# A change to a kernel

A Trainium2 kernel in raw Bass. Each change is traced through the code before it is run; then its result is given, and at the end why.

## The inputs

From the reference program:

~~~python
D_MODEL = 1024
BATCH = 1
SEQ = 512
DEPTH = 1
D_RNN = 1024
N_RNN_BLOCKS = 8
RNN_BLOCK = D_RNN // N_RNN_BLOCKS
CONV_WIDTH = 4
LRU_C = 8.0
HEAD_DIM = 64
N_Q_HEADS = 16
N_KV_HEADS = 4
Q_PER_KV = N_Q_HEADS // N_KV_HEADS
D_ATTN = N_Q_HEADS * HEAD_DIM
D_KV = N_KV_HEADS * HEAD_DIM
WINDOW = 128
BLOCK = 128
ROPE_DIM = HEAD_DIM // 4
ROPE_THETA = 500000.0
NORM_EPS = 1e-6
OFF_RNN_X = 0
OFF_RNN_G = OFF_RNN_X + D_RNN
OFF_Q = OFF_RNN_G + D_RNN
OFF_K = OFF_Q + D_ATTN
OFF_V = OFF_K + D_KV
OFF_ATTN_G = OFF_V + D_KV
OFF_MERGE_R = OFF_ATTN_G + D_ATTN
OFF_MERGE_A = OFF_MERGE_R + D_MODEL
D_IN = OFF_MERGE_A + D_MODEL
DEPTH_2 = 2
N_MIXERS = 2
N_HEADS = 16
GROUP = N_HEADS // N_KV_HEADS
IDX_HEADS = 8
IDX_DIM = 64
TOPK_MAX = 256
Q_BLOCK = 128
ROPE_THETA_2 = 10000.0
CONV_WIDTH_2 = 3
FFN_HIDDEN = int(math.ceil(8 * D_MODEL / 3 / 256) * 256)
N_A = (DEPTH_2 + 1) // 2
N_B = DEPTH_2 // 2
Q_COLS = N_HEADS * HEAD_DIM
K_COLS = N_KV_HEADS * HEAD_DIM
KI_COLS = IDX_DIM
def setup_inputs(seed=0):
    out = dict(first_inputs(seed))
    for name, value in second_inputs(seed + 1).items():
        if name != "x":
            out[name + "_2"] = value
    return out
def setup_inputs(seed=0):
    import zlib
    import numpy as np
    out = dict(_drawn_inputs(seed))
    spreads = {}
    factors = {'norm_g': 7.012,
     'conv_b': 3.225,
     'lru_b_a': 8.0,
     'lru_b_x': 8.0,
     'attn_sinks': 8.0,
     'norm1_g_2': 4.044,
     'norm2_g_2': 6.439,
     'attn_q_norm_g_2': 8.0,
     'attn_k_norm_g_2': 8.0,
     'idx_k_ln_g_2': 8.0,
     'idx_k_ln_b_2': 8.0}
    for name, (base, spread) in spreads.items():
        noise = np.random.default_rng([zlib.crc32(name.encode()), seed]).standard_normal(out[name].shape)
        drawn = base * np.exp(spread * noise) if base else spread * noise
        out[name] = __import__('jax').numpy.asarray(drawn.astype(out[name].dtype))
    for name, factor in factors.items():
        out[name] = (out[name] * factor).astype(out[name].dtype)
    return out
~~~

## The kernel

This version passes the check below. Parts that the changes do not touch are left out, as marked.

~~~python
from contextlib import ExitStack, contextmanager
import math
import numpy as np
import concourse.bass as bass
from concourse import mybir
F32 = mybir.dt.float32
F32R = mybir.dt.float32r
I32 = mybir.dt.int32
ACT = mybir.ActivationFunctionType
ALU = mybir.AluOpType
AXX = mybir.AxisListType.X
P = 128
S = 512
KC = 8
NB = S // P
BIG = KC * S
HD = 64
NKV = 4
TILE = KC * P
HALF = TILE // 2
# ... lines 21 to 35 left out
PRM = {}
# ... lines 37 to 46 left out
        at, n = CST[name]
# ... lines 48 to 112 left out
T_AO2 = T_QKV2 + 17
T_FFN0 = T_AO2 + 8
# ... lines 115 to 129 left out
        self.bank = t0 % 2
# ... lines 131 to 136 left out
    def up(self, instruction, by=1):
# ... lines 138 to 155 left out
def build(nc, x, stream, ada, crow, lru_w, prm, cst, rope1, pos, out):
    with ExitStack() as ctx:
        base = (nc.sbuf_base + 31) // 32 * 32
        cursor = [base]
        def at(name, cols, where=None, dt=F32):
# ... lines 161 to 167 left out
        H_hi = at("H_hi", BIG, unit[1], F32R)
# ... lines 169 to 177 left out
        I = at("I", BIG, unit[6])
# ... lines 179 to 197 left out
        W_hi = at("W_hi", 4 * HALF, dt=F32R)
        W_lo = at("W_lo", 4 * HALF, dt=F32R)
# ... lines 200 to 241 left out
        ps = [ctx.enter_context(nc.psum_tensor(f"bank{b}", [P, S], F32)) for b in range(8)]
# ... lines 243 to 250 left out
        hi_done, lo_done, used = sem("hi_done"), sem("lo_done"), sem("used")
# ... lines 252 to 271 left out
        qcol_mm, kd_across = sem("qcol_mm"), sem("kd_across")
        head_var, head_pow = sem("head_var"), sem("head_pow")
# ... lines 274 to 288 left out
        def pr(name, j=0, n=1):
            a, _ = PRM[name]
            return PR[:, ds(j + a, n)]
        def ch(t, j, n=S):
            return t[:, ds(j * S, n)]
# ... lines 294 to 303 left out
        STEPS = att_steps(1) + att_steps(2)
        PT_COUNT = [0]
        for _, _, ks in STEPS:
# ... lines 307 to 309 left out
        def _(sp):
            def raw(tile, waits=True):
                if waits:
                    sp.wait_ge(lo_done, (tile.n - 3) * 2)
# ... lines 314 to 378 left out
        def _(pe):
            def linear(tile, hi, lo, chunks=KC, first=None, between=None, own=True):
                dst = ps[tile.bank][:]
                free = tile.uses if own else tile.uses - 1
                if not (isinstance(free, int) and free == 0):
                    pe.wait_ge(bank_free[tile.bank], free)
                for half in range(2):
                    sl = (2 * tile.slot + half) % 4
                    pe.wait_ge(lo_done, tile.n * 2 + (half + 1))
                    ks = range(4 * half, min(4 * half + 4, chunks))
                    for k in ks:
                        if first is not None:
                            pe.wait_ge(*first(k))
                        c = sl * HALF + (k % 4) * P
                        wh, wl = W_hi[:, c:c + P], W_lo[:, c:c + P]
                        pe.matmul(dst, wh, ch(hi, k), start=(k == 0), stop=False)
                        pe.matmul(dst, wh, ch(lo, k), start=False, stop=False)
                        mm = pe.matmul(dst, wl, ch(hi, k), start=False, stop=(k == chunks - 1))
                        if k == ks[-1]:
                            mm.then_inc(used, 1)
                        if between is not None:
                            between(k)
            def values(tile, between=None):
                nxt = tile.next()
                pe.wait_ge(bank_free[tile.bank], tile.uses)
                pe.wait_ge(bank_free[nxt.bank], nxt.uses)
                hi2, lo2 = (t[:, :].rearrange("p (t c) -> p t c", t=2) for t in (W_hi, W_lo))
                for k in range(KC):
                    if k % 4 == 0:
                        pe.wait_ge(lo_done, nxt.n * 2 + (k // 4 + 1))
                    c = (k // 4) * HALF + (k % 4) * P
                    wh, wl = hi2[:, :, c:c + P], lo2[:, :, c:c + P]
                    for n in range(NB):
                        dst = ps[n // 2][:, (n % 2) * 256:(n % 2 + 1) * 256].rearrange("p (t c) -> p t c", t=2)
                        hh, hl = (t[:, k * S + n * P:k * S + (n + 1) * P] for t in (H_hi, H_lo))
                        pe.matmul(dst, hh, wh, start=(k == 0 and n % 2 == 0), stop=False, skip_group_check=True)
                        pe.matmul(dst, hh, wl, start=False, stop=False, skip_group_check=True)
                        mm = pe.matmul(dst, hl, wh, start=False, stop=(k == KC - 1), skip_group_check=True)
                    if k % 4 == 3:
                        mm.then_inc(used, 1 if k == 3 else 3)
                    if between is not None:
                        between(k)
            def linear_pair(t0, idx, bank=PAIR_BANK):
                a, b = Tile(t0), Tile(t0 + 1)
                if b.uses:
                    pe.wait_ge(bank_free[b.bank], b.uses)
                for k in range(KC):
                    if k % 4 == 0:
                        pe.wait_ge(lo_done, b.n * 2 + k // 4 + 1)
                    pe.wait_ge(h_hi_done, 8 * idx + k + 1)
                    at = [((2 * tile.slot + k // 4) % 4) * HALF + (k % 4) * P for tile in (a, b)]
                    for dst, c in zip((ps[bank], ps[b.bank]), at):
                        pe.matmul(dst[:], W_hi[:, c:c + P], ch(H_hi, k), start=(k == 0), stop=False)
                        pe.matmul(dst[:], W_lo[:, c:c + P], ch(H_hi, k), start=False, stop=False)
                    pe.wait_ge(h_lo_done, 8 * idx + k + 1)
                    mm = pe.matmul(ps[bank][:], W_hi[:, at[0]:at[0] + P], ch(H_lo, k), start=False, stop=(k == 7))
                    if k % 4 == 3:
                        mm.then_inc(used, 1)
                    mm = pe.matmul(ps[b.bank][:], W_hi[:, at[1]:at[1] + P], ch(H_lo, k), start=False, stop=(k == 7))
                mm.then_inc(used, 2)
            def square_sums(z, parts, last, need=None):
                pe.wait_ge(*(need or ((sq_done, 8 * z + 8) if last else (ss_step, 8 * z + 8 - len(parts)))))
                for i, squares in enumerate(parts):
                    for n in range(NB):
                        c = 4 * i + n
                        mm = pe.matmul(ps[4][:, c:c + 1], squares[:, n * P:(n + 1) * P], cs("sel_all"),
                                       start=(c == 0 and not last), stop=(last and n == NB - 1), skip_group_check=True)
                if last:
                    mm.then_inc(stat_mm, 1)
            def stat_rows(at_col, bank):
                for n in range(NB):
                    mm = pe.transpose(ps[bank][:, n * P:(n + 1) * P],
                                      VC[:, at_col + n:at_col + n + 1].to_broadcast([P, P]), cs("ident"))
                return mm
            def busy(n, tile):
                if tile is None:
                    pe.wait_ge(ones_done, 1)
                    w, moving = YA_hi[:, 0:P], YA_hi[:, 0:S]
                else:
                    pe.wait_ge(lo_done, tile.n * 2 + 1)
                    at = 2 * tile.slot % 4 * HALF
# ... lines 460 to 465 stand in the diff
                if tile is not None:
                    busy(5, tile)
                square_sums(z, (ch(SQ, 1),), True, need)
                busy(4, tile)
                pe.wait_ge(rinv_done, z + 1)
                stat_rows((z % 2) * 24 + 16, 2).then_inc(stat_mm, 1)
                busy(5, tile)
            def gates(i):
                j = U_ORDER[i]
                pe.wait_ge(u_done, i + 1)
                if i:
                    pe.wait_ge(gate_out, 2 * i)
                else:
                    pe.wait_ge(lru_in, 16)
                pe.matmul(ps[3][:], LW[:, j * P:(j + 1) * P], ch(U, j), start=True, stop=True)
                pe.matmul(ps[4][:], LW[:, (KC + j) * P:(KC + j + 1) * P], ch(U, j),
                          start=True, stop=True).then_inc(gate_mm, 1)
            def qk(s, heads=range(4)):
                g, n, keys = STEPS[s]
                w = len(keys) * P
                for h in heads:
                    m = 4 * (s - 16) + h
                    half, chunk = h % 2, 2 * g + h // 2
                    if s < 16:
                        dst = ps[2 + half][:, (h // 2) * 256:(h // 2) * 256 + w]
                        if s and h == 0:
                            pe.wait_ge(ttr_done, 4 * s)
                    else:
                        dst = ps[QK_BANK(s, h)][:, 0:w]
                        if s > 16:
                            pe.wait_ge(ttr_done, 64 + m - (3 if m < 51 else 2))
                    rows = slice(64 * half, 64 * half + 64)
                    k0 = KD_AT(g, half) + keys[0] * P
                    mm = pe.matmul(dst, Q[rows, chunk * S + n * P:chunk * S + (n + 1) * P],
                                   KD[rows, k0:k0 + w],
                                   start=True, stop=True)
                    mm.then_inc(qk_mm, 1)
            def spread(s):
                pe.wait_ge(recip_done, s - 15)
                if s > 16:
                    pe.wait_ge(yt_out, s - 16)
                for h in range(4):
                    odd, c = h % 2, (s % 2) * 24 + 16 + h
                    mm = pe.matmul(ps[6][odd * HD:(odd + 1) * HD, (2 + h // 2) * P:(3 + h // 2) * P],
                                   SM[:, c:c + 1].to_broadcast([P, HD]), cs("ident"), start=True, stop=True)
                mm.then_inc(spread_mm, 1)
            def turn_probs(s):
                g, n, keys = STEPS[s]
                w = len(keys) * P
                SB, width = (SB1, 2 * P) if s < 16 else (SB2, S)
                banks = PT_BANKS[s // 16]
                if s < 16:
                    pe.wait_ge(norm_done, 4 * s + 4)
                else:
                    pe.wait_ge(exp_done, 5 * 16 + 4 * (s - 15))
                if s:
                    pe.wait_ge(pt_out, PT_COUNT[s])
                for c in range(len(keys)):
                    if c == min(2, len(keys) - 1) and 16 <= s < 28:
                        spread(s)
                    for h in range(4):
                        src = (s % 2) * 4 * width + h * w + c * P
                        to = (h % 2 * 2 + h // 2) * P
                        mm = pe.transpose(ps[banks[c]][:, to:to + P], SB[:, src:src + P], cs("ident"))
                    mm.then_inc(pt_mm, 1)
            def pv(s):
                g, n, keys = STEPS[s]
                PT = PT1 if s < 16 else PT2
                if 0 < s <= 16:
                    pe.wait_ge(yy_done, s)
                elif s > 16:
                    pe.wait_ge(yt_out, s - 16)
                if s >= 16:
                    pe.wait_ge(spread_out, s - 15)
                for c, kb in enumerate(keys):
                    if s < 31:
                        pe.wait_ge(pt_out, PT_COUNT[s] + c + 1)
                    else:
                        pe.wait_ge((pt_out, pt_last)[c % 2], (PT_COUNT[s], 0)[c % 2] + c // 2 + 1)
                    at_col = kb * 2 * P + V_ORDER[s // 16][g] * HD
                    for odd in range(2):
                        mm = pe.matmul(ps[6][odd * HD:(odd + 1) * HD, 0:2 * P], V[:, at_col:at_col + HD],
                                       PT[:, c * S + odd * 2 * P:c * S + (odd + 1) * 2 * P],
                                       start=(c == 0), stop=(c == len(keys) - 1))
                mm.then_inc(pv_mm, 1)
            busy(30, None)
            pe.wait_ge(consts_in, 16)
            square_sums(0, (SS,), False, (ss_step, 6))
            norm_stat(0, None, (ss_step, 7))
            linear_pair(T_U, 0, 5)
            for t in range(T_U + 2, T_Q):
                linear(Tile(t), H_hi, H_lo, own=t > 2)
                gates(t - 2)
            linear(Tile(T_Q), H_hi, H_lo, between=lambda k: gates(6 + k // 4) if k in (1, 5) else None)
# ... lines 560 to 565 stand in the diff
            qk(1)
            linear(Tile(T_GA + 1), H_hi, H_lo)
            def filler(t, kind, j):
                if kind == "R":
                    linear(Tile(t), YR_hi, YR_lo, first=(lambda k: (a_lo_done, k + 1)) if j == 0 else None)
                else:
                    linear(Tile(t), H_hi, H_lo)
            for s in range(16):
                pair = FILL[s] if s < len(FILL) else []
                if pair:
                    filler(T_FILL + 2 * s, *pair[0])
                turn_probs(s)
                if s < 14:
                    qk(s + 2)
                if pair:
                    filler(T_FILL + 2 * s + 1, *pair[1])
                if s == 0:
                    pe.wait_ge(v_done, 2)
                pv(s)
            def ma_body(i):
                for q in range(4):
                    tile = Tile(T_MA + q, i)
                    if q % 2 == 0:
                        linear(tile, H_hi, H_lo)
                    else:
                        linear(tile, YA_hi, YA_lo,
                               first=(lambda k: (y_lo_done, 16)) if q == 1 and isinstance(i, int) else None)
            ma_body(0)
            with pe.Fori(1, 4) as i:
                ma_body(i)
            for q in range(8):
                linear(Tile(T_WO + q), MG_hi, MG_lo,
                       first=(lambda k: (a_lo_done, 16 - 8 + k + 1)) if q == 0 else None,
                       between=(lambda k: square_sums(2, (SS, SSG), False) if k == 5 else None) if q == 7 else None)
            busy(5, Tile(T_QKV2))
            square_sums(2, (ch(SQ, 0), ch(SQ, 1)), True)
            busy(6, Tile(T_QKV2))
            pe.wait_ge(rinv_done, 3)
            stat_rows(44, 2).then_inc(stat_mm, 1)
            stat_rows(40, 6).then_inc(stat_mm, 2)
            busy(3, Tile(T_QKV2))
            def head_columns(squares, at_col, bank):
                for n in range(NB):
                    mm = pe.matmul(ps[bank][:, at_col + 2 * n:at_col + 2 * n + 2], squares[:, n * P:(n + 1) * P],
                                   cs("sel_head"), start=True, stop=True)
                return mm
            def head_rows(i):
                pe.wait_ge(krinv, i + 1)
                pe.wait_ge(krow_used, i)
                for n in range(NB):
                    for k in range(2):
                        c = 24 * i + 8 + 2 * n + k
                        mm = pe.matmul(ps[2][k * 64:(k + 1) * 64, n * P:(n + 1) * P],
                                       VK[:, c:c + 1].to_broadcast([P, 64]), cs("ident"), start=True, stop=True)
                mm.then_inc(krow_mm, 1)
            def rot2(i):
                pe.wait_ge(head_in, i + 1)
                pe.wait_ge(rope_done, 10 + i)
                pe.matmul(ps[1 if i == 13 else 3][:], cs("rot2"), ch(QN, (i + 1) % 3), start=True, stop=True).then_inc(rot_mm, 1)
            def index(n, k):
                if k % 2 == 0:
                    return
                chunk = k // 2
                if n == 1 and chunk == 0:
                    pe.wait_ge(wi_done, 2)
                    pe.wait_ge(ki_done, 1)
                if n == 1:
                    pe.wait_ge(rope_done, 10 + chunk + 1)
                for h in (2 * chunk, 2 * chunk + 1):
                    u = IDX_UNIT(n, h)
                    if u >= 2 and (n > 1 or chunk % 2 == 0):
                        pe.wait_ge(relu_done, u - 1)
                    rows, w = slice(64 * (h % 2), 64 * (h % 2) + 64), (n + 1) * P
                    at_col = (chunk % 2) * w if n == 1 else 0
                    mm = pe.matmul(ps[(5, 7)[h % 2]][:, at_col:at_col + w],
                                   QI[rows, chunk * S + n * P:chunk * S + (n + 1) * P],
                                   KI[rows, 0:w], start=True, stop=True)
                    if n > 1 or chunk % 2 == 1:
                        mm.then_inc(idx_mm, 1)
            def in_qi1(k):
# ... lines 646 to 648 left out
                    pe.wait_ge(wi_done, 1)
                    for n in range(NB):
                        mm = pe.transpose(ps[5][:, n * 8:(n + 1) * 8], WIS[64:72, n * P:(n + 1) * P],
                                          CS[64:72, CST["ident"][0] + 64:CST["ident"][0] + 72])
                    mm.then_inc(wi_mm, 1)
                    rot2(0)
                if k == 6:
                    pe.wait_ge(ki_sq, 1)
                    head_columns(ch(SQ, 0), 0, 4).then_inc(kcol_mm, 1)
            def in_qi2(k):
                if k == 3:
                    rot2(1)
                if k == 5:
                    head_rows(0)
            def in_qi3(k):
                if k == 3:
                    pe.wait_ge(ki_normed, 1)
                    pe.matmul(ps[7][:], cs("rot2"), ch(QR, 1), start=True, stop=True).then_inc(ki_rot, 1)
                if k == 5:
                    rot2(2)
            def in_k0(k):
                if k == 3:
                    rot2(3)
            def in_k1(k):
                if k == 2:
                    pe.wait_ge(head_sq, 1)
                    pe.wait_ge(krinv, 1)
                    head_columns(ch(SQ, 0), 8, 4).then_inc(kcol_mm, 1)
                if k == 3:
                    rot2(4)
                if k < 7:
                    index(1, k)
            def in_values(k):
                if k == 1:
                    pe.wait_ge(head_sq, 2)
                    pe.wait_ge(krinv, 2)
                    head_columns(ch(SQ, 1), 16, 4).then_inc(kcol_mm, 1)
                if k == 2:
                    head_rows(1)
                if k == 3:
                    rot2(5)
                index(2, k)
            def in_q(c):
                def body(k):
                    if c < 4 and k == 5:
                        index(3, 2 * c + 1)
                    if c:
                        if k == 2:
                            query_columns(c - 1)
                        if k == 3:
                            rot2(6 + c - 1)
                    if c == 7 and k == 5:
                        pe.wait_ge(kd_across, 64)
                        pe.wait_ge(krow_used, 3)
                        pe.wait_ge(relu_done, IDX_UNITS)
                        qk(16, (0, 1, 2))
                return body
            def query_columns(c):
                pe.wait_ge(head_sq, 3 + c)
                if c == 0:
                    pe.wait_ge(krinv, 3)
                if c == 7:
                    pe.wait_ge(head_var, 4)
                head_columns(ch(SQ, c % 2), 24 + 8 * c if c < 4 else 8 * c,
                             4 if c < 4 or c == 7 else 6).then_inc(qcol_mm, 1)
            linear_pair(T_QKV2, 1)
            for c, body in enumerate((in_qi1, in_qi2, in_qi3, in_k0, in_k1)):
                linear(Tile(T_QKV2 + 2 + c), H_hi, H_lo, between=body, own=c > 0)
            index(1, 7)
            values(Tile(T_QKV2 + 7), between=in_values)
            head_rows(2)
            for c in range(8):
                if c == 5:
                    pe.wait_ge(x_new, 16)
                linear(Tile(T_QKV2 + 9 + c), H_hi, H_lo, between=in_q(c))
            pe.wait_ge(rope_done, 10 + 13)
            qk(16, (3,))
            qk(17, (0, 1))
            pe.wait_ge(bank_free[0], Tile(T_AO2 + T_AO2 % 2).uses)
            pe.wait_ge(bank_free[1], Tile(T_AO2 + 1 - T_AO2 % 2).uses)
# ... lines 729 to 739 stand in the diff
                    pe.wait_ge(head_var, 5)
                if s < 26:
                    qk(s + 2)
                turn_probs(s)
                if s > 27:
                    spread(s)
                if 26 <= s < 30:
                    qk(s + 2)
            pv(31)
            pe.wait_ge(pt_out, PT_COUNT[31] + 2)
            pe.wait_ge(pt_last, 2)
            for q in range(8):
                linear(Tile(T_AO2 + q), YA_hi, YA2_lo, first=(lambda k: (y_lo_done, 32)) if q == 0 else None,
                       between=early_sums(3) if q == 7 else None)
            norm_stat(3, Tile(T_FFN0))
            def segment(t0, bodies, hi, lo, chunks=KC, first=None, pair=None, sums=None):
                def body(i, f, s=None):
                    for q in range(4):
                        linear(Tile(t0 + q, i), hi, lo, chunks, first=f if q == 0 else None,
                               between=early_sums(s) if q == 3 and s is not None else None)
                if pair is not None:
                    linear_pair(t0, pair)
                    linear(Tile(t0 + 2), hi, lo, own=False)
                    linear(Tile(t0 + 3), hi, lo)
                else:
                    body(0, first)
                if sums is not None:
                    body(1, None, sums)
                    return
                if bodies > 1:
                    with pe.Fori(1, bodies) as i:
                        body(i, None)
            def ffn(t_first, layer, idx, pairs0):
                for kind, t0, bodies, _ in ffn_parts(t_first, layer):
                    if kind[0] == "gu":
                        segment(t0, bodies, H_hi, H_lo, pair=idx if kind[1] == 0 else None)
                    else:
                        g = kind[1]
                        need = pairs0 + sum(FFN_GROUPS[:g])
                        segment(t0, bodies, A_hi[g % 2], A_lo[g % 2], FFN_GROUPS[g],
                                first=lambda k, need=need: (a_lo_done, need + k + 1),
                                sums=4 if layer == 0 and g == 2 else None)
            ffn(T_FFN0, 0, 2, 16)
            norm_stat(4, Tile(T_CONV))
            segment(T_CONV, 4, H_hi, H_lo, pair=3)
            segment(T_CONVB, 2, H_hi, H_lo)
            segment(T_CO, 2, B_hi, B_lo, first=lambda k: (a_lo_done, 16 + 22 + k + 1), sums=5)
            norm_stat(5, Tile(T_FFN1))
            ffn(T_FFN1, 1, 4, 16 + 22 + 8)
        @block.scalar
        def _(act):
            def split_hi(tile, halves=range(2), fn=ACT.Copy):
                act.wait_ge(raw_in[tile.slot], tile.turn * 16 + 16)
                for half in halves:
                    sl = (2 * tile.slot + half) % 4
                    if not (isinstance(tile.n, int) and 2 * tile.n + half < 4):
                        act.wait_ge(used, tile.n * 2 + (half - 3))
                    c = tile.slot * TILE + half * HALF
                    act.activation(W_hi[:, sl * HALF:(sl + 1) * HALF], RAW[:, c:c + HALF], fn).then_inc(hi_done, 1)
            def ready(tile):
                act.wait_ge(used, tile.n * 2 + 2)
            def square(k, c, source=X):
                if not (isinstance(c, int) and c < 2):
                    act.wait_ge(ss_step, c - 1)
                act.activation(ch(SQ, k % 2 if isinstance(k, int) else 0), ch(source, k), ACT.Square).then_inc(sq_done, 1)
            def root(z, w):
                act.wait_ge(var_done, z + 1)
                a = (z % 2) * 24
                act.activation(VC[:, a + 8:a + 8 + 4 * w], VC[:, a:a + 4 * w], ACT.Sqrt).then_inc(root_done, 1)
            def norm_hi(idx, shift=None, third=None):
                for k in range(KC):
                    if k == 7 and third is not None:
                        split_hi(third, (0,), ACT.Identity)
                    act.wait_ge(t1_done, 8 * idx + k + 1)
                    if shift is None:
                        ins = act.copy(ch(H_hi, k), ch(G1, k % 2))
                    else:
                        ins = act.activation(ch(H_hi, k), ch(G1, k % 2), ACT.Identity, bias=shift(k))
                    ins.then_inc(h_hi_done, 1)
            def gate_fn(tile, fn, p, dst=None):
# ... lines 820 to 921 left out
            def y_region(t, s):
                g, n, _ = STEPS[s]
# ... lines 924 to 1126 left out
            residual_squares(T_AO2, 24)
            root(3, 1)
            norm_hi(2, lambda k: mod(0, 3, k), Tile(T_FFN0 + 2))
            def ffn(t_first, layer, pairs0, c0):
                pn = pairs0
                for kind, t0, bodies, _ in ffn_parts(t_first, layer):
# ... lines 1133 to 1163 left out
            for kind, t0, bodies, _ in ffn_parts(T_FFN1, 1):
# ... lines 1165 to 1179 left out
        def _(pool):
# ... lines 1181 to 1231 left out
            def y_region(t, s):
                g, n, _ = STEPS[s]
# ... lines 1234 to 1239 left out
        def _(dve):
# ... lines 1241 to 1244 left out
            def split_lo(tile, halves=range(2)):
                for half in halves:
                    sl = (2 * tile.slot + half) % 4
                    dve.wait_ge(hi_done, tile.n * 2 + (half + 1))
                    c = tile.slot * TILE + half * HALF
                    w = slice(sl * HALF, (sl + 1) * HALF)
                    dve.tensor_tensor(W_lo[:, w], RAW[:, c:c + HALF], W_hi[:, w], ALU.subtract).then_inc(lo_done, 1)
# ... lines 1252 to 1294 left out
            def norm_lo(idx, gain, shift=None, third=None):
                def lo(k):
                    dve.wait_ge(h_hi_done, 8 * idx + k + 1)
                    if shift is None:
                        ins = dve.tensor_tensor(ch(H_lo, k), ch(G1, k % 2), ch(H_hi, k), ALU.subtract)
                    else:
                        ins = dve.scalar_tensor_tensor(out=ch(H_lo, k), in0=ch(G1, k % 2), scalar=shift(k),
                                                       in1=ch(H_hi, k), op0=ALU.add, op1=ALU.subtract)
# ... lines 1303 to 1447 left out
            def y_region(t, s):
                g, n, _ = STEPS[s]
# ... lines 1450 to 1841 left out
            residual(T_AO2, 24, 0, 2, 0)
# ... lines 1843 to 2023 left out
        at, n = PRM[name]
# ... lines 2025 to 2057 left out
~~~

## The check

Each version is built for the chip and then run in the instruction-level simulator with its race detector on. The run must end, and the outputs must be finite and agree with the reference within bounds. A version can fail by a data race, a semaphore race, a deadlock, NaN or inf, wrong values, a read of memory that it has not written, or a refusal by the build. The simulator fills memory that was never written with NaN and refuses most reads of bytes that still belong to an earlier tile.

## Change 1, to the kernel above

~~~diff
--- before.py
+++ after.py
@@ -460,6 +460,11 @@
                     w, moving = W_hi[:, at:at + P], W_hi[:, at:at + S]
                 for _ in range(n):
                     pe.matmul(ps[7][:], w, moving, start=True, stop=True)
+            def busy_heads(n):
+                pe.wait_ge(lo_done, T_AO2 * 2 + 1)
+                at = 2 * (T_AO2 % 4) % 4 * HALF
+                for _ in range(n):
+                    pe.matmul(ps[4][:, 2 * P:4 * P], W_hi[:, at:at + P], W_hi[:, at:at + 2 * P], start=True, stop=True)
             def early_sums(z):
                 return lambda k: square_sums(z, (SS,), False) if k == 5 else None
             def norm_stat(z, tile, need=None):
@@ -560,6 +565,8 @@
             for c in range(1, 10):
                 linear(Tile(T_Q + c), H_hi, H_lo)
             values(Tile(T_V))
+            for _ in range(8):
+                pe.matmul(ps[7][:], H_hi[:, 0:P], ch(H_hi, 0), start=True, stop=True)
             pe.wait_ge(rope_done, 10)
             qk(0)
             linear(Tile(T_GA), H_hi, H_lo)
@@ -729,11 +736,14 @@
             rot2(13)
             query_columns(7)
             qk(17, (2, 3))
+            busy_heads(4)
             pe.wait_ge(v_done, 4)
             for s in range(16, 32):
                 if s == 17:
                     pe.wait_ge(head_var, 6)
                     pe.wait_ge(rope_done, 10 + 14)
+                if 16 < s <= 24:
+                    busy_heads(4)
                 if s > 16:
                     pv(s - 1)
                 if s == 16:
~~~

### Trace

1. The diff, hunk by hunk.
- Hunk 1 defines `busy_heads(n)`: it waits `lo_done >= T_AO2*2+1`, reads `W_hi[:, at:at+256]` and writes `ps[4][:, 256:512]` with `start=True`.
- Hunk 2 adds eight matmuls after `values(Tile(T_V))`: they read `H_hi[:, 0:512]` and write all of `ps[7]`, with no wait and no increment.
- Hunk 3 calls `busy_heads(4)` after `qk(17, (2, 3))` and at s = 17..24, ahead of `pv(s - 1)`.

2. Operands. `H_hi` and `W_hi` are both F32R in SBUF. The outputs are [128, 512] and [128, 256] fp32, each inside one bank. `2 * (T_AO2 % 4) % 4 * HALF` parses as ((2·(T_AO2%4)) % 4)·512, which is 0 or 1024. `busy` uses `2 * tile.slot % 4 * HALF`; if slot is n%2 or n%4, both forms agree. The 256 columns stay in one half of 512, so the build has no visible ground for refusal.

3. Can the wait `lo_done >= 2·T_AO2+1` be met? Set n = T_AO2 = T_QKV2+17, assuming `Tile(t).n` is t (the class is left out).
- `split_hi` half 0 waits `used >= 2n-3`.
- The last query tile is T_QKV2+16 = n-1, and its completion gives `used` = 2n. PE issues it before `busy_heads`.
- The load waits `lo_done >= 2(n-3)`, long met.
- What remains is where ACT and DVE place the split of tile n in their programs. If it stands behind a wait on `pt_mm` or `pv_mm` of step 16 or later, PE blocks for ever. Those lines are left out, so the hang is open but not shown.

4. Is the `W_hi` read ordered? The writer is `split_hi`, then `split_lo` waits `hi_done >= 2n+1` and increments `lo_done`, so the read follows the write. The next overwrite of that slot is tile n+2 half 0, which waits `used >= 2(n+2)-3 = 2n+1`. That increment comes from `linear(Tile(T_AO2))` at k = 3, after all `busy_heads` matmuls. The Trainium skill, TensorE: Matmul & The Clock Gate, states matmuls start and end in program order, which closes it.

5. Hunk 2 reads. `values` and the earlier linears already read `H_hi` chunk 0, and `linear(Tile(T_GA), H_hi, H_lo)` reads it afterwards, so the bytes are written and held.

6. Hunk 2 write. On PE, the printed writers of `ps[7]` before this point are only the `busy` calls. The rotations of first-layer rope are not among the printed lines: `rope_done` reaches 10 with no visible `rot1`. The linears at `for c in range(1, 10)` have no `between`, and the three lines before them in the diff region are not printed. `QK_BANK`, `PT_BANKS` and `PAIR_BANK` are also left out. No printed reader of bank 7 is live here.

7. Hunk 3, first call: who uses bank 4?
- `query_columns(7)` runs `head_columns(ch(SQ, 1), 56, 4).then_inc(qcol_mm, 1)`, writing `ps[4][:, 56:64]`.
- Before that write it waits `head_var >= 4`. That guards against earlier readers of bank 4, so `head_var` marks reads of the column sums.
- Columns c = 0..3 go to bank 4, c = 4..6 to bank 6, and c = 7 to bank 4.
- The loop waits `head_var >= 5` at s == 16 and `head_var >= 6` at s == 17. So at least two increments come after 4, and the read of columns 56:64 can only be signalled by one of those.

8. Is that read ordered against the new write? Between `query_columns(7)` and `busy_heads(4)` PE executes `qk(17, (2, 3))`.
- h = 2 has m = 6 and waits `ttr_done >= 67`; h = 3 has m = 7 and waits `ttr_done >= 68`. These are step 16's four heads.
- Then comes `lo_done >= 2n+1`.
- Neither wait names `head_var`. They order the read only if the reading engine places it before step 16's fourth `ttr` or before `split_lo` of tile n.
- Step 16's scores were issued before `query_columns(7)`, and the passing code waits separately for `head_var` 5 and 6 afterwards. This suggests 68 does not imply the read, though the reader's lines are left out.

9. Do disjoint columns help? The write is 256:512 and the read is 56:64, in the same bank and on all four quadrants. The Trainium skill, PSUM — Partial Sum Buffer, states that two engines on one bank and quadrant collide even at different addresses. `start=True` clears bits only, so the data in 56:64 survives; the exposure is the bank conflict.

10. Loop calls. At s = 17 `busy_heads` follows `head_var >= 6`, so the column reads are finished, and this holds for s = 20 and s = 24 too. Whether bank 4 appears in `PT_BANKS[1]` or `QK_BANK` is unprinted; with up to four key blocks it might, and that would add conflicts with readers of columns 256:512. The later `early_sums(3)` starts bank 4 with `start=True` at c = 0, undisturbed.

11. Weighing. The first `busy_heads(4)` writes bank 4 after `qcol_mm` releases a reader of that bank and before PE waits on `head_var` 5 or 6. No printed line orders the two. A hang on the `lo_done` wait rests on unseen placement and ranks lower. An indirect order through `ttr_done` or `lo_done` could still close the gap. The forecast is a PSUM bank race on bank 4.

Verdict before the run: it fails with a data race (chance of passing: 42 in 100).

### Result

The version failed with a data race.

~~~text
PsumBankConflict: PSUM bank conflict (core 0): DVE READ(bank4) and the earlier PE WRITE(bank4) both use PSUM bank 4, partitions 0-31, and nothing orders them: the earlier instruction is PE instruction #2797 and engine DVE is only synchronized with PE instructions through #2793.
Prior Instruction I-4221 :  PE Matmult out=[dt.float32@bank4_set+256:[[512, 128], [1, 256]]] in=[dt.float32r@W_hi_82_set+1024:[[2048, 128], [1, 256]], dt.float32r@W_hi_82_set+1024:[[2048, 128], [1, 128]]] start_tensor_calc=True stop_tensor_calc=True tile_size=(128, 128) tile_position=(0, 0) 
Current Instruction I-14006 : DVE TensorScalarPtr wait:S[qcol_mm]>=8 out=[dt.float32@VQ_111_set+120:[[224, 128], [1, 8]]] in=[dt.float32@bank4_set+56:[[512, 128], [1, 8]], 0.000001] op0=AluOpType.add reverse0=False op1=AluOpType.bypass reverse1=False apply_transpose=False is_tensor_scalar_addr=False is_scalar_tensor_tensor=False is_tensor_tensor_scan=False negate_second_output=False  update:S[head_var]++1
~~~

## Trying a fix

Steps 7 to 9 found this fault: PE #2797 is in the first `busy_heads(4)`, and DVE I-14006 reads `bank4` columns 56:64 after `qcol_mm` 8. The call needs that read's `head_var` increment first, likely the sixth, which PE awaits only at s == 17.

~~~diff
--- before.py
+++ after.py
@@ -737,4 +737,5 @@
             query_columns(7)
             qk(17, (2, 3))
+            pe.wait_ge(head_var, 6)
             busy_heads(4)
             pe.wait_ge(v_done, 4)
~~~

If count 6 is the increment of I-14006, the new wait orders its read before all `busy_heads` writes. DVE was synchronized only through PE #2793, ahead of #2797, so that read needs no later PE work and the earlier wait should not deadlock. Two risks remain: the sixth increment may belong to another instruction, and the loop calls at s = 17..24 may meet an unseen user of bank 4. A pass is more likely than not. Chance of passing: 76 in 100.

The patched version passed the check.

The run confirms that a wait for `head_var` 6 ahead of the first `busy_heads(4)` orders the read and does not hang; the patched version was not run on a chip. It cures the fault and keeps all three hunks. It also orders more than the fault needs: `qk(18)` now stands behind count 6 as well. That I-14006 raises exactly that count was guessed from left-out lines; count 5 was not tried.

## Why change 1 failed

The deciding rule comes from the message and from the Trainium skill, PSUM — Partial Sum Buffer: two engines must be ordered per bank and quadrant, even on disjoint columns. Before the change, the only PE writes between `query_columns(7)` and the loop's first `head_var` wait were those of `qk(17, (2, 3))`, whose banks (`QK_BANK`) are left out. By that page a chip would be harmed if the accesses overlap in time: `PSUM_COLLISION`, status 1004, and likely wrong values read (not run).

The trace in hindsight. Steps 7 to 9 decided it.

Step 6 is false in "the three lines before them in the diff region are not printed": the region begins at `for c in range(1, 10)`, and the line before it, `linear(Tile(T_Q), ...)`, is printed.

Steps 7 and 8 inferred the reader from left-out lines. The message confirms that it updates `head_var`, and that neither `ttr_done >= 68` nor `lo_done` ordered it. The patched version keeps all the filler calls and the `ps[7]` matmuls, so the hang (step 3) and the conflicts in steps 6 and 10 did not arise there in the simulator.

To carry over. When filler matmuls are added into unused columns of a PSUM bank, list every read and write of that bank and quadrant by another engine, and check that a semaphore wait, direct or through a chain, orders each of them before or after the filler; disjoint columns do not separate them.
